# A change to a kernel

A Trainium2 kernel in raw Bass. Each change is traced through the code before it is run; then its result is given, and at the end why.

## The inputs

From the reference program:

~~~python
D_MODEL = 1024
BATCH = 1
SEQ = 512
DEPTH = 2
DEEPNORM_ALPHA = (2 * DEPTH) ** 0.25
DEEPNORM_BETA = (8 * DEPTH) ** -0.25
LN_EPS = 1e-5
ROPE_THETA = 500000.0
ROPE_FRACTION = 4
RWKV_HEAD_DIM = 64
RWKV_DIM = D_MODEL // 2
RWKV_HEADS = RWKV_DIM // RWKV_HEAD_DIM
DECAY_LORA = max(32, int(round(1.8 * D_MODEL ** 0.5 / 32)) * 32)
ICLR_LORA = max(32, int(round(1.8 * D_MODEL ** 0.5 / 32)) * 32)
GATE_LORA = max(32, int(round(0.6 * D_MODEL ** 0.8 / 32)) * 32)
RWKV_GN_EPS = 64e-5
RWKV_PROJ_COLS = 3 * RWKV_DIM + DECAY_LORA + ICLR_LORA + GATE_LORA
MOBA_HEAD_DIM = 128
MOBA_WIDTH = D_MODEL - RWKV_DIM
MOBA_HEADS = MOBA_WIDTH // MOBA_HEAD_DIM
MOBA_BLOCK = 256
MOBA_TOPK = 3
MOBA_Q_CHUNK = 16
AB_IN_COLS = RWKV_PROJ_COLS + 3 * MOBA_WIDTH
AB_OUT_COLS = RWKV_DIM + MOBA_WIDTH
DIL_PAIRS = ((128, 1), (512, 4), (2048, 16))
DIL_GROUPS = len(DIL_PAIRS)
DIL_HEAD_DIM = 128
DIL_HEADS = D_MODEL // DIL_HEAD_DIM
C_WIDTH = DIL_HEADS * DIL_HEAD_DIM
def setup_inputs(seed=0):
    out = dict(first_inputs(seed))
    for name, value in second_inputs(seed + 1).items():
        if name != "x":
            out[name + "_2"] = value
    return out
def setup_inputs(seed=0):
    import zlib
    import numpy as np
    out = dict(_drawn_inputs(seed))
    spreads = {}
    factors = {'ab_w_up': 8.0,
     'ab_a0': 6.435,
     'ab_k_k': 156.455,
     'ab_k_a': 8.0,
     'ab_lnx_g': 8.0,
     'ab_lnx_b': 8.0,
     's5_lambda_re_2': 200.0,
     'mix_gain_2': 3.59,
     'ln_mix_post_2': 3.131,
     'ln_ffn_pre_2': 3.376,
     'ln_ffn_post_2': 48.163,
     's5_lambda_im_2': 24.221,
     's5_b_re_2': 33.704,
     's5_b_im_2': 34.184,
     's5_c_re_2': 34.68,
     's5_c_im_2': 33.864,
     's5_log_dt_2': 24.345}
    for name, (base, spread) in spreads.items():
        noise = np.random.default_rng([zlib.crc32(name.encode()), seed]).standard_normal(out[name].shape)
        drawn = base * np.exp(spread * noise) if base else spread * noise
        out[name] = jnp.asarray(drawn.astype(out[name].dtype))
    for name, factor in factors.items():
        out[name] = (out[name] * factor).astype(out[name].dtype)
    return out
~~~

## The kernel

This version passes the check below. Parts that the changes do not touch are left out, as marked.

~~~python
from collections import namedtuple
from contextlib import ExitStack
import numpy as np
import concourse.bass as bass
from concourse import mybir
F32 = mybir.dt.float32
F32R = mybir.dt.float32r
BF16 = mybir.dt.bfloat16
ALU = mybir.AluOpType
ACT = mybir.ActivationFunctionType
AX = mybir.AxisListType
P = 128
T = 512
D = 1024
KD = D // P
# ... lines 16 to 26 left out
SLOTS = 4
KT = 8
GEMM_BANKS = (0, 1, 2, 3, 7)
SHIFT_BANK, MEAN_BANK, SQUARE_BANK = 4, 5, 6
# ... lines 31 to 56 left out
MAP_AT, MAP_N = offsets(MAP_COLS)
MAP_BASE = 16512
at_of = lambda name: MAP_BASE + MAP_AT[name][0]
# ... lines 60 to 62 left out
LINE_AT = lambda i: at_of("lines") + i * TILE
INV2, SS2, INV, SQ0, SQ1, SUM, SSUM, DELTA = range(8)
# ... lines 65 to 70 left out
    inv = np.float32(500000.0) ** (-np.arange(16, dtype=np.float32) / np.float32(16))
# ... lines 72 to 77 left out
    both = lambda m: np.concatenate([m, m], 0)
# ... lines 79 to 98 left out
class Core:
# ... lines 100 to 107 left out
        self.X = place("X", [P, KD, T], at_of("X"))
        self.Y = place("Y", [P, KD, T], at_of("Y"))
        self.line = [place(f"line{i}", [P, T], LINE_AT(i)) for i in range(8)]
# ... lines 111 to 116 left out
        self.source = [place(n, [P, KD, T], at_of("S") + i * KD * TILE, F32R) for i, n in enumerate(("xh", "xl"))]
        self.hidden = {n: [place(f"{m}{n}", [P, n, T], at_of("H") + i * n * TILE, F32R) for i, m in enumerate(("hh", "hl"))]
                       for n in (*PIECE, FT)}
        self.banks = ctx.enter_context(nc.psum_tensor("banks", [P, 8, T], F32))
        self.psum = [self.banks[:, i, :] for i in range(8)]
# ... lines 122 to 133 left out
    def const(self, name, rows=slice(None)):
        a, b = CONST_AT[name]
        return self.consts[rows, a:b]
# ... lines 137 to 158 left out
class Stage:
    def __init__(self, core, name, at=None, end=None):
        core.stage += 1
        self.core, self.nc, self.tag = core, core.nc, f"{name}{core.stage}_"
# ... lines 163 to 179 left out
    def placed(self, name, shape, at, dt=F32):
        return self.nc.alloc_sbuf_tensor_at(self.tag + name, shape, dt, offset=at)
    def sems(self, names, prefix=""):
        made = [self.nc.alloc_semaphore(self.tag + prefix + n) for n in names.split()]
        self.own += made
        return namedtuple("Semaphores", names)(*made)
    def block(self, pool=None):
        block = self.ctx.enter_context(self.nc.Block(no_gpsimd_drain=True))
        self.cleared, self.core.to_clear = self.core.to_clear, []
# ... lines 189 to 200 left out
def done(eng, ins, sem):
    ins.then_inc(sem, 1)
    COUNTS[sem.name] = COUNTS.get(sem.name, 0) + 1
    eng.wait_ge(sem, COUNTS[sem.name])
COUNTS = {}
def inv_root(act, out, src, sem, bias=0.0, scale=1.0):
    done(act, act.activation(out, src, ACT.Ln, bias=bias, scale=scale), sem)
    done(act, act.activation(out, out, ACT.Exp, scale=-0.5), sem)
class Evac:
    pair = 1
# ... lines 211 to 216 left out
    def dve(self, dve, core, b, i):
        pass
# ... lines 219 to 224 left out
    def __init__(self, Z, off, rms, scale=1.0):
        self.Z, self.off, self.rms, self.scale = Z, off, rms, scale
    def dve(self, dve, core, b, i):
        dve.wait_ge(self.rms.late.inv, 2)
        dve.scalar_tensor_tensor(self.Z[:, b + self.off, :], core.bank(i), self.scale, core.line[INV2][:],
                                 ALU.mult, ALU.mult).then_inc(core.freed(i), 1)
class Residual(Evac):
    def __init__(self, Y, X):
        self.Y, self.X = Y, X
    def dve(self, dve, core, b, i):
        dve.scalar_tensor_tensor(self.Y[:, b, :], self.X[:, b, :], ALPHA, core.bank(i), ALU.mult, ALU.add).then_inc(core.freed(i), 1)
# ... lines 236 to 239 left out
        self.Y = Y
    def dve(self, dve, core, b, i):
        dve.tensor_tensor(self.Y[:, b, :], self.Y[:, b, :], core.bank(i), ALU.add).then_inc(core.freed(i), 1)
    def shifted(self, dve, b, shift):
        return dve.tensor_tensor(self.Y[:, b, :], self.Y[:, b, :], shift, ALU.subtract)
class SquaredRelu(Evac):
    def __init__(self, hh, hl, n, before=None):
        self.hh, self.hl, self.before = hh, hl, before
        self.off = before.off + n if before else 0
    def setup(self, st, tag):
        line = st.core.line
        self.relu, self.sq = (line[SQ0], line[SQ1]), (line[SUM], line[SSUM])
# ... lines 252 to 260 left out
    def dve(self, dve, core, b, i):
        n = self.off + b
        core.wait_left(dve, i)
        relu, sq = self.relu[b % 2], self.sq[b % 2]
        if n >= 2:
            dve.wait_ge(self.s.hidden_lo, n - 1)
        dve.tensor_tensor(sq[:], relu[:], relu[:], ALU.mult).then_inc(self.s.squared, 1)
        dve.wait_ge(self.s.squared, n + 1)
        dve.wait_ge(self.s.hidden_hi, n + 1)
        dve.tensor_tensor(self.hl[:, b, :], sq[:], self.hh[:, b, :].bitcast(F32), ALU.subtract).then_inc(self.s.hidden_lo, 1)
class Gated(Evac):
    pair = 2
# ... lines 273 to 275 left out
        line = st.core.line
# ... lines 277 to 288 left out
        inv = core.line[INV2][:]
# ... lines 290 to 320 left out
    def dve(self, dve, core, b, i):
        tmp, diff, z = self.tmp[b % 2], self.diff, self.order[b]
        if b == 0:
            dve.wait_ge(self.tiles.s.roped, 8)
            for t in self.tmp:
                dve.memset(t[:, 0:1], 0.0).then_inc(self.s.zeroed, 1)
            dve.wait_ge(self.s.zeroed, 2)
            dve.wait_ge(self.params_in, 16)
        core.wait_left(dve, i)
        if b:
            dve.wait_ge(self.s.mixed, b)
        dve.tensor_tensor(diff[:], tmp[:, 0:T], tmp[:, 1:T + 1], ALU.subtract).then_inc(self.s.diffed, 1)
        dve.wait_ge(self.s.diffed, b + 1)
        dve.scalar_tensor_tensor(self.Z[:, z, :], diff[:], core.param("mix", z), tmp[:, 1:T + 1], ALU.mult, ALU.add).then_inc(self.s.mixed, 1)
# ... lines 335 to 361 left out
class Moba:
    FROM = 3
    def __init__(self, core, st, Z, O, tiles, cast):
        self.core, self.Z, self.O, self.tiles, self.cast = core, Z, O, tiles, cast
        Y = core.Y
        self.prob, self.probt = Y[:, 0, :], Y[:, 1, :]
        self.vtok = [Y[:, 2 + i, :].rearrange("p (b k) -> p b k", k=P) for i in range(2)]
        self.nm, self.sum, self.inv = (Y[:, 7, 8 * i:8 * i + 1] for i in range(3))
# ... lines 370 to 374 left out
        core, s = self.core, self.s
# ... lines 376 to 385 left out
        core, s = self.core, self.s
# ... lines 387 to 395 left out
        core, s = self.core, self.s
# ... lines 397 to 403 left out
        core, s = self.core, self.s
# ... lines 405 to 412 left out
    def pe(self, pe, j):
        if self.item(j - 1):
            self.turn(pe, *self.item(j - 1))
        if self.item(j):
            i, h, qb = self.item(j)
            if qb == 0:
                self.values(pe, h)
            self.score(pe, i, h, qb)
# ... lines 421 to 423 left out
    def act(self, act, j):
        core, s = self.core, self.s
        if self.item(j - 1):
# ... lines 427 to 431 left out
            act.activation(self.probt[:, 0:n], core.psum[4][:, 0:n], ACT.Copy).then_inc(s.turned_out, 1)
        if self.item(j):
            i, h, qb = self.item(j)
            if qb == 0:
# ... lines 436 to 438 left out
                act.activation(self.vtok[h % 2], core.psum[5].rearrange("p (b k) -> p b k", k=P), ACT.Copy).then_inc(s.vtok_out, 1)
# ... lines 440 to 443 left out
            act.activation(self.prob[:, 0:n], core.psum[3][:, 0:n], ACT.Exp, bias=self.nm, accum_out=self.sum).then_inc(s.expd, 1)
        if self.item(j - 2) and self.item(j - 2)[2] == NT - 1:
            i, h, qb = self.item(j - 2)
            act.wait_ge(s.mixed, i + 1)
            act.activation(self.O[:, 4 + h, :], core.psum[6], ACT.Copy).then_inc(s.mixed_out, 1)
    def dve(self, dve, j):
        core, s = self.core, self.s
        if self.item(j):
            i, h, qb = self.item(j)
            n = (qb + 1) * P
            dve.wait_ge(s.scored, i + 1)
            dve.tensor_reduce(self.nm, core.psum[3][:, 0:n], AX.X, ALU.max, negate=True).then_inc(s.negmax, 1)
            dve.wait_ge(s.expd, i + 1)
            dve.reciprocal(self.inv, self.sum).then_inc(s.inverted, 1)
            dve.wait_ge(s.inverted, i + 1)
            dve.tensor_scalar(self.prob[:, 0:n], self.prob[:, 0:n], self.inv, None, ALU.mult).then_inc(s.prob_ready, 1)
class RwkvInputs:
    def __init__(self, core, st, Z, small, norm, shift, moba):
        self.core, self.Z, self.shift, self.moba, self.norm = core, Z, shift, moba, norm[:]
        Y = core.Y
# ... lines 464 to 468 left out
        self.s = st.sems("rate_in decay_in kk_sum rk_sum tanhed gate_sig rate decay squared log inv e_neg "
# ... lines 470 to 476 left out
    def middle(self, pe, j):
        core, s = self.core, self.s
        if j == 19:
            pe.wait_ge(core.consts_in, 48)
            pe.wait_ge(self.shift.s.mixed, 1)
            pe.wait_ge(self.moba.s.vtok_out, 4)
            self.rate(pe, 0, 5)
        if j == 23:
            pe.wait_ge(s.decay, 4)
            for c in range(4):
                pe.wait_ge(s.squared, c + 1)
                pe.matmul(core.psum[3 + c], core.const("blk"), self.norm[:, c, :], start=True, stop=True).then_inc(s.kk_sum, 1)
        if j == 25:
            pe.wait_ge(s.clamped, 1)
            for c in range(4):
                pe.wait_ge(s.rk, c + 1)
                pe.matmul(core.psum[3 + c], core.const("blk"), self.rk[c], start=True, stop=True).then_inc(s.rk_sum, 1)
    def pe(self, pe, j):
        s = self.s
        if j == 19:
            pe.wait_ge(self.moba.s.expd, 16)
            self.rate(pe, 1, 3)
        if j == 20:
            pe.wait_ge(self.moba.s.turned_out, 16)
            self.rate(pe, 2, 4)
            pe.wait_ge(s.rate, 1)
            self.rate(pe, 3, 5)
        if j == 21:
            pe.wait_ge(s.tanhed, 1)
            pe.wait_ge(self.moba.s.mixed_out, 4)
            for c, ready in enumerate((2, 2, 3, 4)):
                pe.wait_ge(s.rate, ready)
                self.decay(pe, c, self.DECAY_BANKS[c])
    def act(self, act, j):
        core, s, Z = self.core, self.s, self.Z
        if 16 <= j < 20:
            c = j - 16
            act.wait_ge(s.kk_raw, c + 1)
            act.activation(self.norm[:, c, :], self.kk[:, c, :], ACT.Square).then_inc(s.squared, 1)
        if j == 19:
            act.wait_ge(self.shift.s.mixed, 3)
# ... lines 518 to 530 left out
        if j == 23:
            act.wait_ge(s.clamped, 1)
            act.activation(self.norm, self.norm, ACT.Ln).then_inc(s.log, 1)
            act.wait_ge(s.log, 1)
            act.activation(self.norm, self.norm, ACT.Exp, scale=-0.5).then_inc(s.inv, 1)
        if j == 25:
            act.wait_ge(s.cum, 4)
            act.wait_ge(s.kk_unit, 1)
            act.activation(self.norm, self.cum, ACT.Exp, scale=DECAY).then_inc(s.e_neg, 1)
    def dve(self, dve, j):
        core, s, k, a, kk = self.core, self.s, self.k, self.a, self.kk
        if 15 <= j < 19:
            c = j - 15
            dve.wait_ge(self.shift.s.mixed, 4 + c)
# ... lines 545 to 557 left out
        if j == 22:
            dve.wait_ge(self.moba.s.mixed, 16)
            for c in range(4):
                dve.wait_ge(s.decay, c + 1)
                dve.tensor_tensor_scan(self.cum[:, c, :], core.const("chunk"), self.lw[:, c, :], 0.0, ALU.mult, ALU.add).then_inc(s.cum, 1)
        if j == 23:
            dve.wait_ge(s.kk_sum, 4)
            dve.tensor_scalar(self.norm, core.banks[:, 3:7, :], 1e-24, None, ALU.max).then_inc(s.clamped, 1)
            dve.wait_ge(self.shift.s.mixed, 11)
# ... lines 567 to 570 left out
        if j == 24:
            dve.wait_ge(s.cum, 4)
            dve.tensor_tensor(self.lw, self.cum, self.lw, ALU.subtract).then_inc(s.before, 1)
            dve.wait_ge(s.inv, 1)
            dve.tensor_tensor(kk, kk, self.norm, ALU.mult).then_inc(s.kk_unit, 1)
            dve.wait_ge(s.kk_unit, 1)
            dve.tensor_tensor(a, kk, a, ALU.mult).then_inc(s.b, 1)
        if j == 25:
            dve.wait_ge(s.b, 1)
            dve.wait_ge(s.rk, 4)
            dve.wait_ge(s.e_neg, 1)
            dve.tensor_tensor(a, a, self.norm, ALU.mult).then_inc(s.scaled, 1)
            dve.tensor_tensor(k, k, self.norm, ALU.mult).then_inc(s.scaled, 1)
# ... lines 584 to 607 stand in the diff
        inv_root(act, core.line[INV2][:], core.psum[MEAN_BANK], self.inv, core.param("eps_rms"))
class LayerNorm:
    shifts = True
# ... lines 611 to 617 stand in the diff
        self.b0 = b0
    def tile_ready(self, eng, b):
        if b < 2:
            eng.wait_ge(self.s.centred, b + 1)
        else:
            self.core.wait_left(eng, self.b0 + b)
    def pe_shift(self, pe):
# ... lines 625 to 641 stand in the diff
        if b >= 2:
            dve.wait_ge(s.pre, b - 1)
            dve.tensor_tensor(Y[:, b, :], Y[:, b, :], core.bank(self.b0 + b), ALU.add).then_inc(core.freed(self.b0 + b), 1)
        else:
            evac.dve(dve, core, b, self.b0 + b)
        if b == 1:
            dve.wait_ge(s.shift, 1)
            for k in range(2):
                core.wait_left(dve, self.b0 + k)
                dve.tensor_tensor(Y[:, k, :], Y[:, k, :], shift, ALU.subtract).then_inc(s.centred, 1)
        if 1 <= b < KD - 1:
            evac.shifted(dve, b + 1, shift).then_inc(s.pre, 1)
    def act_block(self, act, b):
        core, s = self.core, self.s
        for k in {0: (), 1: (0, 1)}.get(b, (b,)):
            self.tile_ready(act, k)
            if k >= 2:
                act.wait_ge(s.ssum, max(1, k - 2))
            act.activation(core.line[(SQ0, SQ1)[k % 2]][:], core.Y[:, k, :], ACT.Square).then_inc(s.sq, 1)
        if b == KD - 2:
            act.preload_act_table_set("natural_log_exp_and_others")
    def pool(self, gp):
        core, s, Y, line = self.core, self.s, self.core.Y, self.core.line
        self.tile_ready(gp, 1)
        done(gp, gp.tensor_tensor(line[SUM][:], Y[:, 0, :], Y[:, 1, :], ALU.add), s.sum)
        gp.wait_ge(s.sq, 2)
        done(gp, gp.tensor_tensor(line[SSUM][:], line[SQ0][:], line[SQ1][:], ALU.add), s.ssum)
        for k in range(2, KD - 1):
            self.tile_ready(gp, k)
# ... lines 671 to 686 stand in the diff
            act.wait_ge(s.scaled, k + 1)
            y = core.Y[:, k, :]
            gain, bias = ("gpre", "bpre") if self.late else (self.gain, self.bias)
            act.activation(self.xh[:, k, :], y, ACT.Identity, bias=core.param(bias, k), scale=core.param(gain, k)).then_inc(s.src_hi, 1)
            act.activation(core.X[:, k, :], y, ACT.Identity, bias=core.param(self.bias, k), scale=core.param(self.gain, k)).then_inc(s.x, 1)
            if self.late:
                act.wait_ge(s.x, k + 1)
                self.late.square(act, k)
            if self.spill:
                act.dma_start(core.io["kept"][:, k * T:(k + 1) * T], core.X[:, k, :]).then_inc(self.spill, 16)
# ... lines 697 to 708 stand in the diff
            dve.wait_ge(s.x, k + 1)
            hi = self.xh[:, k, :].bitcast(F32)
            if self.late:
# ... lines 712 to 730 stand in the diff
    def __init__(self, core, st, tag, post, parts=None, pre=None, restored=None):
        self.core, self.post, self.pre, self.restored = core, post, pre, restored
        self.s = st.sems("sq ssum e2 inv normed x x_pool src_hi src_lo", tag + "rms_")
        self.src_hi, self.src_lo = self.s.src_hi, self.s.src_lo
        if pre:
            self.xh, self.xl = parts
# ... lines 737 to 749 stand in the diff
        core, s = self.core, self.s
        core.wait_left(act, self.b0 + b)
        if b >= 2:
            act.wait_ge(s.ssum, max(1, b - 2))
        act.activation(core.line[(SQ0, SQ1)[b % 2]][:], core.Y[:, b, :], ACT.Square).then_inc(s.sq, 1)
        if b == KD - 2:
            act.preload_act_table_set("natural_log_exp_and_others")
    def pool(self, gp):
        core, s, line = self.core, self.s, self.core.line
        gp.wait_ge(s.sq, 2)
        done(gp, gp.tensor_tensor(line[SSUM][:], line[SQ0][:], line[SQ1][:], ALU.add), s.ssum)
# ... lines 761 to 769 stand in the diff
    def act_tail(self, act):
        core, s, line = self.core, self.s, self.core.line
        act.wait_ge(s.e2, 1)
        inv_root(act, line[INV][:], core.psum[SQUARE_BANK], s.inv, core.param("eps_rms"))
        if self.late:
            for k in range(KD):
                act.wait_ge(s.x, k + 1)
                act.activation(self.xh[:, k, :], core.X[:, k, :], ACT.Copy, scale=core.param(self.pre, k)).then_inc(s.src_hi, 1)
                self.late.square(act, k)
    def dve_tail(self, dve):
        core, s, X, Y, line = self.core, self.s, self.core.X, self.core.Y, self.core.line
        def low(k):
            dve.wait_ge(s.src_hi, k + 1)
            dve.scalar_tensor_tensor(self.xl[:, k, :], X[:, k, :], core.param(self.pre, k), self.xh[:, k, :].bitcast(F32),
                                     ALU.mult, ALU.subtract).then_inc(s.src_lo, 1)
        def norm(k):
            dve.scalar_tensor_tensor(Y[:, k, :], Y[:, k, :], core.param(self.post, k), line[INV][:], ALU.mult, ALU.mult).then_inc(s.normed, 1)
# ... lines 787 to 796 stand in the diff
            if self.late and k:
                low(k - 1)
        if self.late:
            low(KD - 1)
    def store(self, eng, tiles, sem):
        out = self.core.io["out"].rearrange("p (k t) -> p k t", t=T)
        for k in tiles:
            if k % 2:
                eng.wait_ge(self.s.x_pool, k // 2 + 1)
            else:
                eng.wait_ge(self.s.x, k // 2 + 1)
            eng.dma_start(out[:, k, :], self.core.X[:, k, :]).then_inc(sem, 16)
        eng.wait_ge(sem, 16 * len(tiles))
class Split:
    late = None
    def __init__(self, st, src, parts, landed=None):
        self.src, self.landed = src, landed
        self.xh, self.xl = parts
        s = st.sems("src_hi src_lo", "split_")
        self.src_hi, self.src_lo = s
    def high(self, act, k):
        if self.landed:
            act.wait_ge(self.landed[k], 16)
        act.activation(self.xh[:, k, :], self.src[:, k, :], ACT.Copy).then_inc(self.src_hi, 1)
    def low(self, dve, k):
        dve.wait_ge(self.src_hi, k + 1)
        dve.tensor_tensor(self.xl[:, k, :], self.src[:, k, :], self.xh[:, k, :].bitcast(F32), ALU.subtract).then_inc(self.src_lo, 1)
class Hidden:
    late = None
    def __init__(self, parts, lo=None, before=0):
        self.xh, self.xl = parts
        self.src_lo, self.before = lo, before
    def high(self, act, k):
        pass
    def low(self, dve, k):
        pass
class Product:
    def __init__(self, core, st, tag, n_blocks, kts, segments, source, norm=None, beside=(), ring=GEMM_BANKS, ahead=()):
        self.core, self.source, self.norm, self.beside = core, source, norm, beside
        self.ahead = ahead
        self.kts, self.U = kts, len(kts)
        self.u0, self.b0 = core.n_units, core.n_blocks
# ... lines 839 to 843 left out
        self.of_block = []
# ... lines 845 to 850 left out
        self.n_outer = 0 if isinstance(source, Hidden) else 2 if isinstance(source, Split) else 3
class Chain:
    def __init__(self, core, st, parts, aside=None, split_before=False, split_on=False):
        self.core, self.parts, self.aside = core, parts, aside
        self.u0, self.end = parts[0].u0, parts[-1].u0 + parts[-1].n
        self.n_head = 0 if split_before else SLOTS
        self.splits = self.end + SLOTS if split_on else self.end
# ... lines 858 to 860 left out
        core = self.core
# ... lines 862 to 865 left out
    def loads(self, sp):
        core, upto = self.core, min(self.splits + RAW, len(self.core.stream))
        for u in range(core.n_loaded, upto):
            self.load(sp, u)
        core.n_loaded = upto
    def high(self, act, u):
        core = self.core
        n = core.stream[u][1] * P
        act.wait_ge(core.w_landed[u % RAW], 16 * (u // RAW + 1))
        act.activation(core.w_hi[u % SLOTS][:, 0:n], core.raw[u % RAW][:, 0:n], ACT.Copy).then_inc(core.hi_ready, 1)
    def low(self, dve, u):
        core = self.core
        n = core.stream[u][1] * P
        dve.wait_ge(core.hi_ready, u + 1)
        hi, lo = self.slot(u)
        dve.tensor_tensor(lo[:, 0:n], core.raw[u % RAW][:, 0:n], hi[:, 0:n].bitcast(F32), ALU.subtract).then_inc(core.split_ready, 1)
    def act(self, act):
        core, first = self.core, self.parts[0].source
        for i in range(self.n_head):
            self.high(act, self.u0 + i)
            for k in {0: (0,), 1: range(1, KD)}.get(i, ()):
                first.high(act, k)
        for part in self.parts:
            for side, steps in part.ahead:
                for j in sum(steps, ()):
                    side.act(act, j)
            for j in range(part.n):
# ... lines 893 to 899 stand in the diff
                if (j + 1) % part.U == 0:
                    b = j // part.U
                    e, nth = part.of_block[b]
                    if (nth + 1) % e.pair == 0:
                        e.act(act, core, nth, part.b0 + b)
                    if part.norm:
# ... lines 906 to 913 stand in the diff
                    self.aside[0](act)
    def dve(self, dve):
        core, first = self.core, self.parts[0].source
        for part in self.parts:
            for _, e in part.segments:
                e.start(dve)
        for i in range(self.n_head):
            self.low(dve, self.u0 + i)
            for k in {0: (0,), 1: range(1, KD)}.get(i, ()):
                first.low(dve, k)
        for part in self.parts:
            for side, steps in part.ahead:
                for j in sum(steps, ()):
                    side.dve(dve, j)
            for j in range(part.n):
# ... lines 929 to 947 stand in the diff
                    self.aside[1](dve)
    def bank_for(self, pe, i):
        self.core.wait_free(pe, i)
        return self.core.bank(i)
    def pe(self, pe):
        core = self.core
        for part in self.parts:
            src = part.source
            if part.n_outer:
                self.outer(pe, part)
            for j in range(part.n_outer, part.n):
                u = part.u0 + j
                b, i = divmod(j, part.U)
                pe.wait_ge(core.split_ready, u + 1)
                bank = self.bank_for(pe, part.b0 + b) if i == 0 else core.bank(part.b0 + b)
                hi, lo = self.slot(u)
                before = sum(part.kts[:i])
                for k in range(part.kts[i]):
                    kk = before + k
                    if b == 0 and not part.n_outer and src.src_lo:
                        pe.wait_ge(src.src_lo, src.before + kk + 1)
                    w = slice(k * P, (k + 1) * P)
                    last = i == part.U - 1 and k == part.kts[i] - 1
                    pe.matmul(bank, hi[:, w], src.xh[:, kk, :], start=kk == 0, stop=False)
# ... lines 972 to 984 stand in the diff
                part.norm.pe_tail(pe)
    def outer(self, pe, part):
        core, src = self.core, part.source
        units = range(part.n_outer)
        banks = [core.bank(part.b0 + i) for i in units]
        for k in range(KD):
            w = slice(k * P, (k + 1) * P)
            for i in units:
                hi, lo = self.slot(part.u0 + i)
                if k == 0:
                    pe.wait_ge(core.split_ready, part.u0 + i + 1)
                    self.bank_for(pe, part.b0 + i)
                if i == 0:
                    pe.wait_ge(src.src_hi, k + 1)
                pe.matmul(banks[i], hi[:, w], src.xh[:, k, :], start=k == 0, stop=False)
                pe.matmul(banks[i], lo[:, w], src.xh[:, k, :], start=False, stop=False)
# ... lines 1001 to 1003 left out
            pe.wait_ge(src.src_lo, k + 1)
            for i in units:
                hi, lo = self.slot(part.u0 + i)
                mm = pe.matmul(banks[i], hi[:, w], src.xl[:, k, :], start=False, stop=k == KD - 1)
# ... lines 1008 to 1015 left out
    def run(self, st, pool=None, sync=None, scalar_first=None, scalar_last=None):
# ... lines 1017 to 1036 left out
def rwkv(core, Z, O, small, gate):
    nc, Y = core.nc, core.Y
# ... lines 1039 to 1041 left out
    with Stage(core, "rwkv") as st:
# ... lines 1043 to 1055 left out
        Nt, X = chunked(kk), chunked(k)
        Arb, Aak, Ark = chunked(lw), chunked(a), chunked(r)
        XT = chunked(Y[:, 0:4, :])
        s = st.sems("e_before e_in elast_kept at_ready rt_ready bonus_ready "
# ... lines 1060 to 1073 left out
        def diagonal(act, to, src, sem):
            for e in range(2):
                act.activation(to[half(e), :, 64 * e:64 * e + 64], src[half(e)], ACT.Copy).then_inc(sem, 1)
        def pool(gp):
            for i in range(2):
                gp.memset(diag[i][:], 0.0).then_inc(s.zeroed, 1)
# ... lines 1080 to 1098 left out
        def _(act):
            for c in range(4):
                act.activation(at[:, c], chunked(lw)[:, c], ACT.Exp, scale=-DECAY).then_inc(s.e_before, 1)
            for c in range(4):
                act.activation(rt[:, c], chunked(cum)[:, c], ACT.Exp, scale=-DECAY).then_inc(s.e_in, 1)
            for q in range(12):
                act.wait_ge(s.tok, q + 1)
                act.activation((tokB, tokK, tokV)[q // 4][:, q % 4], core.psum[tok_bank(q)].rearrange("p (n t) -> p n t", t=C), ACT.Copy).then_inc(s.tok_out, 1)
            act.wait_ge(s.zeroed, 2)
            for c in range(4):
# ... lines 1109 to 1111 left out
                if c == 0:
                    for i in range(4):
                        act.wait_ge(s.gate, i + 1)
                        act.activation(gate[:, i, :], core.psum[3 + i], ACT.Copy).then_inc(s.gate_out, 1)
# ... lines 1116 to 1125 left out
            def square(n):
                act.wait_ge(s.centred, n + 1)
                act.activation(rt[:, :, n], at[:, :, n], ACT.Square).then_inc(s.squared, 1)
            def logs(n):
                inv = chunked(r)[:, :, n]
                act.wait_ge(s.var, n + 1)
                act.activation(inv, quarters(core.psum[5]), ACT.Ln, bias=core.param("eps_gn"), scale=1.0 / 64).then_inc(s.log, 1)
                act.wait_ge(s.log, n + 1)
                act.activation(inv, inv, ACT.Exp, scale=-0.5).then_inc(s.inv, 1)
# ... lines 1135 to 1148 left out
        def _(dve):
# ... lines 1150 to 1174 left out
            for l in range(1, 6):
                for c in range(4):
# ... lines 1177 to 1183 left out
                    if l < 5:
                        dve.tensor_tensor(X[:, c], X[:, c], prod[0][:], ALU.add).then_inc(s.x_next, 1)
# ... lines 1186 to 1227 left out
        def _(pe):
# ... lines 1229 to 1289 left out
            def mean(n):
# ... lines 1291 to 1294 left out
            def var(n):
# ... lines 1296 to 1299 left out
            for n in range(NCH):
                H = Hs[n % 2]
# ... lines 1302 to 1343 left out
        self.core, self.x = core, x
# ... lines 1345 to 1348 left out
    def pe(self, pe, j):
        pass
# ... lines 1351 to 1353 left out
        core, s, x, l = self.core, self.s, self.x, self.l
# ... lines 1355 to 1364 left out
        core, s, x, l, cum, parts, mid = self.core, self.s, self.x, self.l, self.cum, self.parts, self.mid
# ... lines 1366 to 1398 left out
        self.core, self.q, self.k, self.v, self.gates = core, q, k, v, gates
# ... lines 1400 to 1402 left out
        self.nm, self.sum, self.inv = (st.placed("fox_" + n, [P, 1], small + 32 * i) for i, n in enumerate(("nm", "sum", "inv")))
# ... lines 1404 to 1416 left out
        core, s = self.core, self.s
# ... lines 1418 to 1430 left out
        core, s = self.core, self.s
# ... lines 1432 to 1441 left out
        core, s = self.core, self.s
# ... lines 1443 to 1448 left out
    def pe(self, pe, j):
        i = self.item(j)
        if i == 0:
            self.transpose_values(pe, 0)
        if 1 <= i <= 16:
            self.turn(pe, i - 1)
        if 0 <= i < 16:
            self.score(pe, i)
        if i == 16:
            self.mix(pe, 15)
# ... lines 1459 to 1465 left out
        core, s = self.core, self.s
# ... lines 1467 to 1488 left out
    def dve(self, dve, j):
        pass
    def maxima(self, dve, j):
        core, s = self.core, self.s
# ... lines 1493 to 1515 left out
        self.core, self.Z, self.scan, self.to = core, Z, scan, to
        self.s = st.sems("log logsig b conv delta", "late_")
    def act(self, act, j):
        core, s, tmp, f = self.core, self.s, self.to.first, self.Z[:, 2:4, :]
# ... lines 1520 to 1528 left out
        core, s, tmp, b, f = self.core, self.s, self.to.first, self.to.b, self.Z[:, 2:4, :]
# ... lines 1530 to 1545 left out
    def pool(self, gp):
        s, b = self.s, self.to.b
        gp.wait_ge(s.b, 2)
        for i, (m, to) in enumerate(((1, self.to.first), (2, self.to.second))):
            if i:
                gp.wait_ge(self.scan.s.x_used, 6)
            d, bb = Hgrn.blocks(to[:], m), Hgrn.blocks(b[:], m)
            gp.tensor_tensor(d, bb, bb[:, :, m - 1:m].broadcast_to([P, T // m, 2 * m]), ALU.subtract).then_inc(s.delta, 1)
        gp.wait_ge(s.delta, 2)
# ... lines 1555 to 1557 left out
        gates.b0 = forget.b0 = scan.b0 = prepare.b0 = b0
    def pe(self, pe, j):
        self.forget.pe(pe, j)
        self.scan.pe(pe, j)
# ... lines 1562 to 1567 left out
    def dve(self, dve, j):
        self.gates.dve(dve, j)
        self.forget.maxima(dve, j)
        self.scan.dve(dve, j)
        self.forget.normalise(dve, j)
        self.prepare.dve(dve, j)
class Mlstm:
    def __init__(self, core, st, Z, source, low, conv, at):
        self.core, self.Z, self.conv = core, Z, conv
        self.source, self.top, self.low_row = source[32:36], source[64:68], low[32:36]
        self.E, self.PT = (st.placed(n, [P, 2, T], at + i * TILE) for n, i in (("E", 6), ("PT", 12)))
        self.low, self.den = st.placed("low", [P, T], at + 14 * TILE), st.placed("den", [P, T], at + 15 * TILE)
# ... lines 1580 to 1585 left out
    def pool(self, gp):
        s = self.s
        gp.memset(self.parts[:], 0.0).then_inc(s.zeroed, 1)
        for h in range(4):
            gp.memset(self.vaug[:, h, :, HALF_ROWS[1 - h % 2]], 1.0).then_inc(s.ones, 1)
    def score(self, pe, i):
        core, s = self.core, self.s
# ... lines 1593 to 1606 left out
        core, s, Y = self.core, self.s, self.core.Y
# ... lines 1608 to 1646 left out
        core, s = self.core, self.s
# ... lines 1648 to 1677 left out
    def dve(self, dve, step):
        core, s, conv = self.core, self.s, self.conv
# ... lines 1680 to 1692 left out
        elif step == "silu":
            for c in range(4):
                dve.wait_ge(s.sig, c + 1)
                scale = 1.0 if c < 2 else 64 ** -0.5
# ... lines 1697 to 1716 left out
        self.core, self.b = core, made.b
        self.kk, self.qe, self.ke = (st.sb("hg_" + n, [P, 2, T]) for n in ("k", "qe", "ke"))
        self.W = [st.sb(f"hg_W{i}", [P, 2, T]) for i in range(2)]
        self.S, self.part = st.sb("hg_S", [P, 2, NCH, C]), st.sb("hg_part", [P, 2, NCH, C])
        self.tokV, self.tokK = (st.sb("hg_" + n, [P, 2, NCH, C]) for n in ("tokV", "tokK"))
        self.elast = st.sb("hg_elast", [P, 2, NCH])
        self.H, self.spread = (st.sb("hg_" + n, [P, 2, C * (NCH - 1)]) for n in ("H", "spread"))
        self.delta = [made.first, made.second]
# ... lines 1725 to 1730 left out
    def pool(self, gp):
        s, b = self.s, self.b
        for i, m in list(enumerate(self.LEVELS))[2:]:
            gp.wait_ge(s.expd, 2 * i - 2)
            d, bb = self.blocks(self.delta[i % 2][:], m), self.blocks(b[:], m)
            gp.tensor_tensor(d, bb, bb[:, :, m - 1:m].broadcast_to([P, T // m, 2 * m]), ALU.subtract).then_inc(s.delta, 1)
        gp.wait_ge(s.delta, len(self.LEVELS) - 2)
    def act(self, act, step):
        core, s, b, ke, qe = self.core, self.s, self.b, self.ke, self.qe
# ... lines 1740 to 1765 left out
        core, s = self.core, self.s
        m = 6 if i == 0 else i - 1
        mask = core.const("lmask")[:, m * C:(m + 1) * C].rearrange("p (o t) -> p o t", o=1).broadcast_to([P, 2 * NCH, C])
        bank = core.banks[:, 0:2, :].rearrange("p c (n t) -> p (c n) t", t=C)
# ... lines 1770 to 1778 left out
        core, s, b, ke, qe, kk = self.core, self.s, self.b, self.ke, self.qe, self.kk
# ... lines 1780 to 1823 left out
        core, s, tokV, tokK = self.core, self.s, self.tokV, self.tokK
# ... lines 1825 to 1872 left out
        line = st.core.line
# ... lines 1874 to 1886 left out
        act.activation(self.laid(r, z), self.timed(r, core.bank(i)), ACT.Copy, scale=P ** -0.5 if r < 3 else 1.0).then_inc(core.freed(i), 1)
# ... lines 1888 to 1903 left out
class Dilated:
# ... lines 1905 to 1908 left out
    late = None
    def __init__(self, core, st, ring, parts):
        self.core, self.ring = core, ring
        self.xh, self.xl = parts
        line = core.line
# ... lines 1914 to 1922 left out
        self.src_hi, self.src_lo = self.s.src_hi, self.s.src_lo
# ... lines 1924 to 1934 left out
        core, s, identb = self.core, self.s, self.core.mask("identb")
# ... lines 1936 to 1946 left out
        both = [core.masks[:, m:m + 2 * P] for m in masks]
# ... lines 1948 to 1961 left out
    def values(self, pe, h, half):
# ... lines 1963 to 1968 left out
        for b in range(NT):
            src = residue[:, b, :] if half else v[:, b * P:(b + 1) * P]
# ... lines 1971 to 1980 left out
    def turn(self, pe, h, n):
# ... lines 1982 to 1985 left out
        for b in range((3, 4, 4)[n]):
            src = self.res[h % 2][:, 2 * b * P:(2 * b + 1) * P] if n == 2 else self.band[h % 2][:, (3 * n + b) * P:(3 * n + b + 1) * P]
# ... lines 1988 to 2008 left out
    def pe(self, pe, j):
        for h, n in self.heads_at(j, (6, 7, 8)):
            self.turn(pe, h, n)
        for h, r in self.heads_at(j, (0, 1, 2, 3)):
            self.score(pe, h, r)
        for h, _ in self.heads_at(j, (4,)):
            self.values(pe, h, 0)
# ... lines 2016 to 2215 left out
    def pe(self, pe, step):
        core, s = self.core, self.s
        if step == "sig":
            return
        i = self.ORDER.index(step)
        if i:
            pe.wait_ge(s.log, i)
        else:
            pe.wait_ge(self.hgrn.s.tok_out, 4)
        pe.wait_ge(s.squared, i + 1)
        pe.matmul(core.psum[2], core.const("blk"), self.sq[:], start=True, stop=True).then_inc(s.total, 1)
# ... lines 2227 to 2253 left out
        def pool(gp):
            mlstm.pool(gp)
            hgrn.pool(gp)
# ... lines 2257 to 2452 left out
    def pool(self, gp):
        s, fwd = self.s, self.fwd
        for g in range(8):
            c, d, R, I = self.cs[:, g, :], self.sn[:, g, :], self.R[g % 2], self.I[g % 2]
            gp.wait_ge(s.scan, 2 * g + 2)
            gp.tensor_tensor(fwd[0][:], R[:], c, ALU.mult).then_inc(s.forward, 1)
            gp.tensor_tensor(fwd[1][:], I[:], d, ALU.mult).then_inc(s.forward, 1)
            gp.wait_ge(s.forward, 4 * g + 2)
            gp.tensor_tensor(R[:], R[:], d, ALU.mult).then_inc(s.forward, 1)
            gp.tensor_tensor(I[:], I[:], c, ALU.mult).then_inc(s.forward, 1)
            gp.wait_ge(s.forward, 4 * g + 4)
            gp.tensor_tensor(c, fwd[0][:], fwd[1][:], ALU.subtract).then_inc(s.x_ready, 1)
            gp.tensor_tensor(d, I[:], R[:], ALU.add).then_inc(s.x_ready, 1)
            gp.wait_ge(s.x_ready, 2 * g + 2)
RWKV_ORDER = (12, 13, 14, 4, 5, 6, 7, 0, 1, 2, 3, 8, 9, 10, 11)
def load_and_project(core, Z, O, small, norm):
    with Stage(core, "load") as st:
# ... lines 2470 to 2477 left out
        shift = Shift(Z, LINE_AT(4), RWKV_ORDER, core.params_in, tiles)
# ... lines 2479 to 2481 left out
        def pool(gp):
            gp.dma_start(core.params[:, 0:PARAM_N], core.io["params"]).then_inc(core.params_in, 16)
            gp.dma_start(core.consts[:], core.io["consts"]).then_inc(core.consts_in, 16)
            gp.dma_start(masks[:], core.io["masks"]).then_inc(core.consts_in, 16)
            for n, v in (("eps_ln", LN_EPS), ("eps_gn", GN_EPS), ("eps_rms", RMS_EPS)):
                gp.memset(core.param(n), v).then_inc(s.set_eps, 1)
            gp.wait_ge(core.consts_in, 32)
            done(gp, gp.tensor_copy(core.masks[:], masks[:]), s.cast)
            gp.dma_start(small, core.io["small"].rearrange("p (j t) -> p j t", t=T)[:, 0:3, :]).then_inc(core.consts_in, 16)
# ... lines 2491 to 2500 left out
def down(core, st, tag, parts, h, first, made=None, norm=None):
    n = h[0].shape[1]
    out = Residual(core.Y, core.X) if first else Accumulate(core.Y)
    source = Hidden(h, made.s.hidden_lo, made.off) if made else Hidden(h)
# ... lines 2505 to 2532 left out
        def pool(gp):
            ln2.pool(gp)
            ln1.pool(gp)
# ... lines 2536 to 2560 left out
        def pool(gp):
            tables(gp)
            ln2.pool(gp)
            scan.pool(gp)
            prepare.pool(gp)
# ... lines 2566 to 2578 left out
        def pool(gp):
            mixed.pool(gp)
            final.pool(gp)
# ... lines 2582 to 2686 left out
def kernel(**inputs):
# ... lines 2688 to 2691 left out
    io = {n: nc.dram_tensor(f"in_{n}", v.shape, mybir.dt.from_np(v.dtype), kind="ExternalInput").ap() for n, v in arrays.items()}
    io["out"] = nc.dram_tensor("out_x", (P, KD * T), F32, kind="ExternalOutput").ap()
    io["kept"] = nc.dram_tensor("kept", (P, KD * T), F32, kind="Internal").ap()
# ... lines 2695 to 2698 left out
~~~

## The check

Each version is built for the chip and then run in the instruction-level simulator with its race detector on. The run must end, and the outputs must be finite and agree with the reference within bounds. A version can fail by a data race, a semaphore race, a deadlock, NaN or inf, wrong values, a read of memory that it has not written, or a refusal by the build. The simulator fills memory that was never written with NaN and refuses most reads of bytes that still belong to an earlier tile.

## Change 1, to the kernel above

~~~diff
--- before.py
+++ after.py
@@ -584,24 +584,23 @@
 class Late:
     def __init__(self, core, st, tag):
         self.core = core
+        self.squares = st.placed(tag + "late_squares", [P, KD, T], at_of("H"))
         s = st.sems("sq summed total inv", tag + "late_")
         self.sq, self.summed, self.total, self.inv = s
     def square(self, act, k):
-        core = self.core
-        if k >= 2:
-            act.wait_ge(self.summed, max(1, k - 2))
-        act.activation(core.line[(SQ0, SQ1)[k % 2]][:], core.X[:, k, :], ACT.Square).then_inc(self.sq, 1)
-    def pool(self, gp):
-        line = self.core.line
-        gp.wait_ge(self.sq, 2)
-        done(gp, gp.tensor_tensor(line[SS2][:], line[SQ0][:], line[SQ1][:], ALU.add), self.summed)
-        for k in range(2, KD):
-            gp.wait_ge(self.sq, k + 1)
-            done(gp, gp.tensor_tensor(line[SS2][:], line[SS2][:], line[(SQ0, SQ1)[k % 2]][:], ALU.add), self.summed)
+        act.activation(self.squares[:, k, :], self.core.X[:, k, :], ACT.Square).then_inc(self.sq, 1)
+    def dve(self, dve):
+        z = self.squares
+        dve.wait_ge(self.sq, KD)
+        dve.tensor_tensor(z[:, 0:4, :], z[:, 0:4, :], z[:, 4:8, :], ALU.add).then_inc(self.summed, 1)
+        dve.wait_ge(self.summed, 1)
+        dve.tensor_tensor(z[:, 0:2, :], z[:, 0:2, :], z[:, 2:4, :], ALU.add).then_inc(self.summed, 1)
+        dve.wait_ge(self.summed, 2)
+        dve.tensor_tensor(z[:, 0, :], z[:, 0, :], z[:, 1, :], ALU.add).then_inc(self.summed, 1)
     def pe(self, pe):
         core = self.core
-        pe.wait_ge(self.summed, KD - 1)
-        pe.matmul(core.psum[MEAN_BANK], core.const("mean"), core.line[SS2][:], start=True, stop=True).then_inc(self.total, 1)
+        pe.wait_ge(self.summed, 3)
+        pe.matmul(core.psum[MEAN_BANK], core.const("mean"), self.squares[:, 0, :], start=True, stop=True).then_inc(self.total, 1)
     def act(self, act):
         core = self.core
         act.wait_ge(self.total, 1)
@@ -611,7 +610,7 @@
     def __init__(self, core, st, tag, gain, bias, parts, rms=False, spill=None):
         self.core, self.gain, self.bias, self.spill = core, gain, bias, spill
         self.xh, self.xl = parts
-        self.s = st.sems("shift centred pre sq sum ssum delta e2 kept var inv less less_pool scaled src_hi x src_lo", tag + "ln_")
+        self.s = st.sems("shift centred pre sq sum ssum delta e2 kept var inv less scaled src_hi x src_lo", tag + "ln_")
         self.src_hi, self.src_lo = self.s.src_hi, self.s.src_lo
         self.late = Late(core, st, tag) if rms else None
     def setup(self, b0):
@@ -625,17 +624,18 @@
         core = self.core
         core.wait_left(pe, self.b0)
         pe.matmul(core.psum[SHIFT_BANK], core.const("tile_mean"), core.Y[:, 0, :], start=True, stop=True).then_inc(self.s.shift, 1)
+    def pe_early(self, pe):
+        core, s, mean = self.core, self.s, self.core.const("mean")
+        pe.wait_ge(s.sum, KD - 2)
+        pe.matmul(core.psum[MEAN_BANK], mean, core.line[SUM][:], start=True, stop=False)
+        pe.wait_ge(s.ssum, KD - 2)
+        pe.matmul(core.psum[SQUARE_BANK], mean, core.line[SSUM][:], start=True, stop=False)
     def pe_tail(self, pe):
-        core, s = self.core, self.s
-        delta, e2, mean = core.psum[MEAN_BANK], core.psum[SQUARE_BANK], core.const("mean")
-        pe.wait_ge(s.sum, KD - 2)
-        pe.matmul(delta, mean, core.line[SUM][:], start=True, stop=False)
-        pe.wait_ge(s.ssum, KD - 2)
-        pe.matmul(e2, mean, core.line[SSUM][:], start=True, stop=False)
+        core, s, mean = self.core, self.s, self.core.const("mean")
         self.tile_ready(pe, KD - 1)
-        pe.matmul(delta, mean, core.Y[:, KD - 1, :], start=False, stop=True).then_inc(s.delta, 1)
+        pe.matmul(core.psum[MEAN_BANK], mean, core.Y[:, KD - 1, :], start=False, stop=True).then_inc(s.delta, 1)
         pe.wait_ge(s.sq, KD)
-        pe.matmul(e2, mean, core.line[SQ1][:], start=False, stop=True).then_inc(s.e2, 1)
+        pe.matmul(core.psum[SQUARE_BANK], mean, core.line[SQ1][:], start=False, stop=True).then_inc(s.e2, 1)
     def dve_block(self, dve, evac, b):
         core, s, Y = self.core, self.s, self.core.Y
         shift = core.psum[SHIFT_BANK]
@@ -671,16 +671,10 @@
             done(gp, gp.tensor_tensor(line[SUM][:], line[SUM][:], Y[:, k, :], ALU.add), s.sum)
             gp.wait_ge(s.sq, k + 1)
             done(gp, gp.tensor_tensor(line[SSUM][:], line[SSUM][:], line[(SQ0, SQ1)[k % 2]][:], ALU.add), s.ssum)
-        gp.wait_ge(s.kept, 2)
-        for k in range(4, KD):
-            gp.tensor_tensor(Y[:, k, :], Y[:, k, :], line[DELTA][:], ALU.subtract).then_inc(s.less_pool, 1)
-        if self.late:
-            self.late.pool(gp)
     def act_tail(self, act):
         core, s, line = self.core, self.s, self.core.line
         act.wait_ge(s.delta, 1)
         act.activation(line[INV2][:], core.psum[MEAN_BANK], ACT.Square).then_inc(s.kept, 1)
-        act.activation(line[DELTA][:], core.psum[MEAN_BANK], ACT.Copy).then_inc(s.kept, 1)
         act.wait_ge(s.var, 1)
         inv_root(act, line[INV][:], line[INV2][:], s.inv, core.param("eps_ln"))
         for k in range(KD):
@@ -697,12 +691,9 @@
     def dve_tail(self, dve):
         core, s, Y, line = self.core, self.s, self.core.Y, self.core.line
         def less(k):
-            dve.tensor_tensor(Y[:, k, :], Y[:, k, :], line[DELTA][:], ALU.subtract).then_inc(s.less, 1)
+            dve.tensor_tensor(Y[:, k, :], Y[:, k, :], core.psum[MEAN_BANK], ALU.subtract).then_inc(s.less, 1)
         def scale(k):
-            if k < 4:
-                dve.wait_ge(s.less, k + 1)
-            else:
-                dve.wait_ge(s.less_pool, k - 3)
+            dve.wait_ge(s.less, k + 1)
             dve.tensor_tensor(Y[:, k, :], Y[:, k, :], line[INV][:], ALU.mult).then_inc(s.scaled, 1)
         def low(k):
             dve.wait_ge(s.src_hi, k + 1)
@@ -712,19 +703,19 @@
                 dve.scalar_tensor_tensor(self.xl[:, k, :], core.X[:, k, :], core.param("pre", k), hi, ALU.mult, ALU.subtract).then_inc(s.src_lo, 1)
             else:
                 dve.tensor_tensor(self.xl[:, k, :], core.X[:, k, :], hi, ALU.subtract).then_inc(s.src_lo, 1)
+        dve.wait_ge(s.kept, 1)
         dve.wait_ge(s.e2, 1)
-        dve.wait_ge(s.kept, 1)
         dve.tensor_tensor(line[INV2][:], core.psum[SQUARE_BANK], line[INV2][:], ALU.subtract).then_inc(s.var, 1)
-        dve.wait_ge(s.kept, 2)
         less(0)
         less(1)
         dve.wait_ge(s.inv, 2)
-        for k in range(KD):
+        scale(0)
+        scale(1)
+        for k in range(2, KD):
+            less(k)
+            low(k - 2)
             scale(k)
-            if 0 < k < 3:
-                less(k + 1)
-            if k >= 1:
-                low(k - 1)
+        low(KD - 2)
         low(KD - 1)
 class RmsPost:
     shifts = False
@@ -737,13 +728,14 @@
         self.late = Late(core, st, tag) if pre else None
     def setup(self, b0):
         self.b0 = b0
+    def pe_early(self, pe):
+        core, s = self.core, self.s
+        pe.wait_ge(s.ssum, KD - 2)
+        pe.matmul(core.psum[SQUARE_BANK], core.const("mean"), core.line[SSUM][:], start=True, stop=False)
     def pe_tail(self, pe):
         core, s = self.core, self.s
-        e2, mean = core.psum[SQUARE_BANK], core.const("mean")
-        pe.wait_ge(s.ssum, KD - 2)
-        pe.matmul(e2, mean, core.line[SSUM][:], start=True, stop=False)
         pe.wait_ge(s.sq, KD)
-        pe.matmul(e2, mean, core.line[SQ1][:], start=False, stop=True).then_inc(s.e2, 1)
+        pe.matmul(core.psum[SQUARE_BANK], core.const("mean"), core.line[SQ1][:], start=False, stop=True).then_inc(s.e2, 1)
     def dve_block(self, dve, evac, b):
         evac.dve(dve, self.core, b, self.b0 + b)
     def act_block(self, act, b):
@@ -761,9 +753,7 @@
         for k in range(2, KD - 1):
             gp.wait_ge(s.sq, k + 1)
             done(gp, gp.tensor_tensor(line[SSUM][:], line[SSUM][:], line[(SQ0, SQ1)[k % 2]][:], ALU.add), s.ssum)
-        if self.late:
-            self.late.pool(gp)
-        else:
+        if not self.late:
             for k in range(1, KD, 2):
                 gp.wait_ge(s.normed, k + 1)
                 gp.tensor_tensor(core.X[:, k, :], core.X[:, k, :], core.Y[:, k, :], ALU.add).then_inc(s.x_pool, 1)
@@ -787,10 +777,8 @@
         if self.restored:
             dve.wait_ge(self.restored, 16)
         dve.wait_ge(s.inv, 2)
-        norm(0)
         for k in range(KD):
-            if k + 1 < KD:
-                norm(k + 1)
+            norm(k)
             if self.late or k % 2 == 0:
                 dve.wait_ge(s.normed, k + 1)
                 dve.tensor_tensor(X[:, k, :], X[:, k, :], Y[:, k, :], ALU.add).then_inc(s.x, 1)
@@ -893,7 +881,7 @@
                 u = part.u0 + j
                 ends = part.norm and j == part.n - 1
                 act.wait_ge(core.unit_used, u + 1)
-                if u + SLOTS < self.splits and not ends:
+                if u + SLOTS < self.splits and not part.norm:
                     self.high(act, u + SLOTS)
                 if part.source.late and j == 1:
                     part.source.late.act(act)
@@ -906,8 +894,8 @@
                         part.norm.act_block(act, b)
                 if ends:
                     part.norm.act_tail(act)
-                    if u + SLOTS < self.splits:
-                        self.high(act, u + SLOTS)
+                if part.norm and u + SLOTS < self.splits:
+                    self.high(act, u + SLOTS)
                 for side in part.beside:
                     side.act(act, j)
                 if self.aside and u == self.u0 + 8:
@@ -929,19 +917,23 @@
                 u = part.u0 + j
                 ends = part.norm and j == part.n - 1
                 dve.wait_ge(core.unit_used, u + 1)
-                if u + SLOTS < self.splits and not ends:
+                if u + SLOTS < self.splits and not part.norm:
                     self.low(dve, u + SLOTS)
-                if (j + 1) % part.U == 0:
-                    b = j // part.U
-                    e, nth = part.of_block[b]
-                    if part.norm:
-                        part.norm.dve_block(dve, e, b)
-                    elif (nth + 1) % e.pair == 0:
-                        e.dve(dve, core, nth, part.b0 + b)
+                late = part.source.late
+                if late and j == 0:
+                    late.dve(dve)
+                for i in (0, 1) if late and j == 1 else () if late and j == 0 else (j,):
+                    if (i + 1) % part.U == 0:
+                        b = i // part.U
+                        e, nth = part.of_block[b]
+                        if part.norm:
+                            part.norm.dve_block(dve, e, b)
+                        elif (nth + 1) % e.pair == 0:
+                            e.dve(dve, core, nth, part.b0 + b)
                 if ends:
                     part.norm.dve_tail(dve)
-                    if u + SLOTS < self.splits:
-                        self.low(dve, u + SLOTS)
+                if part.norm and u + SLOTS < self.splits:
+                    self.low(dve, u + SLOTS)
                 for side in part.beside:
                     side.dve(dve, j)
                 if self.aside and u == self.u0 + 8:
@@ -972,13 +964,15 @@
                     pe.matmul(bank, hi[:, w], src.xl[:, kk, :], start=False, stop=False)
                     mm = pe.matmul(bank, lo[:, w], src.xh[:, kk, :], start=False, stop=last)
                     if k == MIDDLE:
+                        if src.late and j == part.n_outer + 1:
+                            src.late.pe(pe)
                         for side in part.beside:
                             side.middle(pe, j)
+                    if part.norm and j == part.n - 1 and k == part.kts[i] - 2:
+                        part.norm.pe_early(pe)
                 mm.then_inc(core.unit_used, 1)
                 if part.norm and part.norm.shifts and b == max(1, part.n_outer) and i == 0:
                     part.norm.pe_shift(pe)
-                if src.late and j == part.n_outer:
-                    src.late.pe(pe)
                 for side in part.beside:
                     side.pe(pe, j)
             if part.norm:
~~~

### Trace

1. Hunks in order.
- `Late`: the running sum over `line[SQ0]`, `line[SQ1]`, `line[SS2]` on gp becomes `squares` [P,8,512] F32 at `at_of("H")`, three adds on dve, and `summed` counting to 3 instead of 7.
- `LayerNorm` sems: `less_pool` goes.
- `pe_tail` splits; `pe_early` starts the groups in banks 5 and 6.
- The gp `less` loop and the `DELTA` copy go; `kept` counts to 1.
- `dve_tail`: `less` reads bank 5; new order of `less`, `low`, `scale`.
- `RmsPost`: `pe_early`, no late gp work, `norm(k)` with no lookahead.
- `Chain.act` and `Chain.dve`: in a part with a norm, `high` and `low` move behind the block work; with a late source, dve runs `late.dve` at j=0 and evacuates blocks 0 and 1 at j=1.
- `Chain.pe`: `late.pe` moves from the end of j=n_outer to `MIDDLE` of j=n_outer+1; `pe_early` is called at k=kts-2 of the last unit.

2. `Late` semaphores. `square` increments `sq` once for each k, 0 to 7, so 8. `dve.wait_ge(self.sq, KD)` meets all eight. Add 1 writes tiles 0..3 from 0..3 and 4..7; `summed` 1; add 2 writes 0..1; `summed` 2; add 3 writes tile 0; `summed` 3. Every dependent pair on dve has a wait between, which the Trainium skill's Vector page requires on one engine. `pe.wait_ge(self.summed, 3)` covers the operand. The in-place operands coincide element for element, and half the tiles is a separate range. The sum is over all 8 tiles, as `mean` needs.

3. Does anything live in H when `squares` is written? `hidden` stands at H and is the source of a `down` product. In `LayerNorm.act_tail` the squares follow `act.wait_ge(s.delta, 1)`, and `delta` is attached to a matmul issued after every matmul of that product. The skill's TensorE page says matmuls complete in program order, so the hidden reads are over. In `RmsPost` the same holds through `e2`. The dve reads of `hh` in `SquaredRelu.dve` precede `hidden_lo`, which PE waited for. `self.xh`, given in `parts`, might lie in H for some caller; those calls are left out, though `core.source` stands at S.

4. Who overwrites `squares` next? The scaled evacuation writes Z after `dve.wait_ge(self.rms.late.inv, 2)`, which follows `total`, which follows the PE read. `Gated` has `pair = 2`, so its first `e.act` is at j=1, behind `part.source.late.act(act)` in the same iteration. Whether a U=1, pair-1 evacuation could write H on act at j=0 cannot be told from the printed lines; `SquaredRelu` shows no use of `INV2` in its printed lines, while `Gated` reads it.

5. `less` now reads `core.psum[MEAN_BANK]` on dve. Act reads the same bank for `Square`; dve waits `kept` 1 first, so the two readers never meet. PE finished the group at `delta`, before `kept`. One PSUM input and one SBUF input is legal on dve. Next PE write to bank 5: `late.pe`, after `summed` 3, later on dve than `less(7)` and also through `scaled`, `x`, `sq`. Without late, the next product waits `src_hi` 8, which follows `scaled` 8 and so `less` 8. No conflict there. A side writing bank 5 still needs the `src_hi` waits of `outer` before it in PE order.

6. `dve_tail` by hand. less 0, less 1, inv, scale 0 (less 1), scale 1 (less 2). k=2: less 2, low 0 (`src_hi` 1, from act after `scaled` 1), scale 2. k=7: less 7, low 5, scale 7. Then low 6 and low 7. Eight scales, eight lows, in order; act's `scaled` k+1 is always ahead. `kept` and `less_pool` have no remaining wait beyond what is issued. `INV2` is rewritten by `var` only after `kept` 1.

7. `pe_early`. `sum` is 1 for tiles 0 and 1, plus k=2..6: 6 = KD-2; `ssum` likewise. Can PE stall for ever inside the last unit? gp needs tile 6 and `sq` 7. These need the last unit of block 6 used, dve_block 6 and act_block 6, whose waits are on `pre`, freed counts and `ssum` 4. None needs the last unit. The groups live in banks 5 and 6, so `start=True` clears no bits of block 7's bank. It would be skipped only if the last `kts` were 1; those values are left out, `KT = 8` being a hint.

8. `high` and `low` behind the blocks. dve_block 1 waits `shift`, issued after PE block max(1, n_outer), unit i=0. With U=1, n_outer=3 that is unit 3, and units up to 3 were split before the part or at the previous part's end. With a Hidden source the shift comes at unit U, no later than 2U-1. Act's block waits `centred` from the dve of the same iteration, whose earlier lows depend only on earlier highs. No cycle.

9. `late.pe` at j=4 (n_outer 3) against `late.act` at act's j=1. PE needs `split_ready` u0+5. Act issues `high(u0+4)` at j=0, dve `low(u0+4)` at j=0 before `late.dve`. Act issues `high(u0+5)` before `late.act`. Then `bank_for` of block 4: with `GEMM_BANKS` five banks hold blocks 0 to 4 unevacuated, block 4 taking one freed by the previous product. A ring of four would wait for block 0's evacuation, which waits `late.inv`: a deadlock. The ring of each call is left out; the default has five.

10. dve at j=1: loop `(0, 1)` with U=1 evacuates 0 then 1; `Gated` acts only on i=1. At j=2 the normal path resumes, and block 5 then finds a freed bank. A side waiting on block 0 during j=0 is not visible.

11. `RmsPost.dve_tail`: norm k, wait `normed` k+1, add for late or even k; gp takes odd k after `normed` k+1. `low(k-1)` waits `src_hi` k, act after `x` k. Counts agree.

12. gp now leaves `ln2.pool` sooner, so `scan.pool` starts sooner; it begins with its own `gp.wait_ge(s.scan, 2 * g + 2)`, and `prepare.pool` begins with its own `gp.wait_ge(s.b, 2)`.

13. Weighing. No printed line yields a fault. The riskiest new access is `squares` over H, closed by `act.wait_ge(s.delta, 1)` before and `late.inv` after; the next risk is the fifth bank at j=4, closed by the five banks of `GEMM_BANKS`, with the unseen ring as the open point. The forecast is that the version passes, with deadlock or a race in H as the alternatives.

Verdict before the run: it passes the check (chance of passing: 77 in 100).

### Result

The version passed the check. It also gave the right result on a Trainium2 chip.

## Why change 1 passed

A near version failed with a data race:

~~~text
PsumBankConflict: PSUM bank conflict (core 0): Activation READ(banks) and the earlier DVE READ(banks) both use PSUM bank 5, partitions 0-31, and nothing orders them: the earlier instruction is DVE instruction #399 and engine Activation is only synchronized with DVE instructions through #398.
Prior Instruction I-5092 : DVE TensorTensor wait:S[first3_aln_delta]>=1 out=[dt.float32@Y_53_set:[[4096, 128], [1, 512]]] in=[dt.float32@Y_53_set:[[4096, 128], [1, 512]], dt.float32@banks_set+2560:[[4096, 128], [1, 512]]] op=AluOpType.subtract  update:S[first3_aln_less]++1
[cut]
~~~

From that version to this one:

~~~diff
--- before.py
+++ after.py
@@ -704,9 +704,8 @@
             else:
                 dve.tensor_tensor(self.xl[:, k, :], core.X[:, k, :], hi, ALU.subtract).then_inc(s.src_lo, 1)
-        dve.wait_ge(s.delta, 1)
+        dve.wait_ge(s.kept, 1)
+        dve.wait_ge(s.e2, 1)
+        dve.tensor_tensor(line[INV2][:], core.psum[SQUARE_BANK], line[INV2][:], ALU.subtract).then_inc(s.var, 1)
         less(0)
-        dve.wait_ge(s.e2, 1)
-        dve.wait_ge(s.kept, 1)
-        dve.tensor_tensor(line[INV2][:], core.psum[SQUARE_BANK], line[INV2][:], ALU.subtract).then_inc(s.var, 1)
         less(1)
         dve.wait_ge(s.inv, 2)
~~~

It could most easily have broken in bank 5. `less(k)` now has DVE read `core.psum[MEAN_BANK]`, the bank that Activation reads for `Square` into `line[INV2]`, and both become possible once `delta` reaches 1. `dve.wait_ge(s.kept, 1)` stands before the variance step and before `less(0)`. `kept` is incremented by that `Square` itself, so Activation's read is complete before any `less`.

In the near version `less(0)` stood right after `dve.wait_ge(s.delta, 1)`, and the `kept` wait came after it. The message names bank 5 and the DVE subtract with `wait:S[first3_aln_delta]>=1` and `update:S[first3_aln_less]++1`, that is `less(0)`; its operand at `banks_set+2560` is 5 × 512. The Activation instruction is not printed; it is likely the `Square`, which also waits only for `delta`.

The rule comes from a skill page, and the message agrees: the Trainium skill's PSUM page says that two engines on one bank and quadrant at once collide, reads against reads included. The near version on a chip: not run.

Before the change, `less` read `line[DELTA]` in SBUF, and both reads of bank 5 in `act_tail` were Activation's.

The trace in hindsight. Step 5 decided it: DVE waits for `kept` 1, so the two readers of bank 5 never meet, which is just what the near version lacked. Step 13 ranked `squares` over H as the riskiest access, while the near version's failure lay in bank 5, already closed by step 5.

Steps 3, 4, 9 and 10 rest partly on left-out lines: the callers' `parts`, the other evacuations, the ring of each call and the sides; step 7 on the last `kts`. For this program the pass settles the overlap in H, the bank for block 4 at j=4 and the earlier start of `scan.pool`. The chip run adds a right result there.

To carry over. When a change makes one engine read a PSUM bank directly where it used an SBUF copy, look for another engine's read of that bank, and check that one of the two reads is ordered after the other's completion, as here by a wait on that reader's own completion before the new read. A shared wait on the matmul orders neither reader after the other.
